# A change to a kernel

A Trainium2 kernel in raw Bass. Each change is traced through the code before it is run; then its result is given, and at the end why.

## The inputs

From the reference program:

~~~python
D_MODEL = 1024
BATCH = 1
SEQ = 128
DEPTH = 2
DEC_BATCH = 1
DEC_SEQ = 512
PAST_LEN = 128
GRID_W = 64
N_MIXERS = 2
N_ATTN_LAYERS = (DEPTH + N_MIXERS - 1) // N_MIXERS
N_POOL_LAYERS = DEPTH // N_MIXERS
N_HEADS = 8
N_KV_HEADS = 2
HEAD_DIM = 128
GROUP = N_HEADS // N_KV_HEADS
QKV_DIM = (N_HEADS + 2 * N_KV_HEADS) * HEAD_DIM
ROPE_AXIS_DIM = HEAD_DIM // 2
ROPE_THETA = 10000.0
Q_BLOCK = 128
POOL_WINDOWS = (2, 4, 8, 16)
N_POOL_GROUPS = 4
POOL_GROUP_DIM = D_MODEL // N_POOL_GROUPS
PEER_HEADS = 8
PEER_N_KEYS = 128
PEER_N_EXPERTS = PEER_N_KEYS * PEER_N_KEYS
PEER_TOPK = 16
PEER_QUERY_DIM = 256
PEER_HALF = PEER_QUERY_DIM // 2
PEER_BLOCK = 128
EPS = 1e-6
kernel_name = "hybrid_dit_gqa_pool_peer_step"
_drawn_inputs = setup_inputs
def setup_inputs(seed: int = 0) -> dict:
    key = jax.random.key(seed)
    ks = jax.random.split(key, 24)
    f32 = jnp.float32
    nrm = lambda k, shp: jax.random.normal(k, shp, f32)
    return {
        "x_prompt": nrm(ks[0], (BATCH, SEQ, D_MODEL)),
        "x_sample": nrm(ks[1], (DEC_BATCH, DEC_SEQ, D_MODEL)),
        "cache_k": nrm(ks[2], (DEC_BATCH, N_ATTN_LAYERS, PAST_LEN, N_KV_HEADS, HEAD_DIM)),
        "cache_v": nrm(ks[3], (DEC_BATCH, N_ATTN_LAYERS, PAST_LEN, N_KV_HEADS, HEAD_DIM)),
        "c": nrm(ks[4], (DEC_BATCH, D_MODEL)),
        "c_ctx": nrm(ks[5], (D_MODEL,)),
        "ada_w": nrm(ks[6], (DEPTH, D_MODEL, 6 * D_MODEL)) * (0.5 * D_MODEL ** -0.5),
        "ada_b": nrm(ks[7], (DEPTH, 6 * D_MODEL)) * 0.02,
        "norm_mix_g": 1.0 + 0.1 * nrm(ks[8], (DEPTH, D_MODEL)),
        "norm_ffn_g": 1.0 + 0.1 * nrm(ks[9], (DEPTH, D_MODEL)),
        "final_norm_g": 1.0 + 0.1 * nrm(ks[10], (D_MODEL,)),
        "attn_w_qkv": nrm(ks[11], (N_ATTN_LAYERS, D_MODEL, QKV_DIM)) * D_MODEL ** -0.5,
        "attn_q_norm_g": 1.0 + 0.1 * nrm(ks[12], (N_ATTN_LAYERS, HEAD_DIM)),
        "attn_k_norm_g": 1.0 + 0.1 * nrm(ks[13], (N_ATTN_LAYERS, HEAD_DIM)),
        "attn_w_o": nrm(ks[14], (N_ATTN_LAYERS, N_HEADS * HEAD_DIM, D_MODEL)) * (N_HEADS * HEAD_DIM) ** -0.5,
        "pool_w": nrm(ks[15], (N_POOL_LAYERS, N_POOL_GROUPS, POOL_GROUP_DIM, POOL_GROUP_DIM)) * POOL_GROUP_DIM ** -0.5,
        "pool_scale": 1.0 + 0.1 * nrm(ks[16], (N_POOL_LAYERS, D_MODEL)),
        "peer_wq": nrm(ks[17], (DEPTH, D_MODEL, PEER_HEADS * PEER_QUERY_DIM)) * D_MODEL ** -0.5,
        "peer_keys": nrm(ks[18], (DEPTH, PEER_HEADS, 2, PEER_N_KEYS, PEER_HALF)) * PEER_HALF ** -0.5,
        "peer_u": nrm(ks[19], (DEPTH, PEER_N_EXPERTS, D_MODEL)) * D_MODEL ** -0.5,
        "peer_v": nrm(ks[20], (DEPTH, PEER_N_EXPERTS, D_MODEL)),
    }
def setup_inputs(seed=0):
    import zlib
    import numpy as np
    out = dict(_drawn_inputs(seed))
    spreads = {}
    factors = {'attn_q_norm_g': 2.679}
    for name, (base, spread) in spreads.items():
        noise = np.random.default_rng([zlib.crc32(name.encode()), seed]).standard_normal(out[name].shape)
        drawn = base * np.exp(spread * noise) if base else spread * noise
        out[name] = __import__('jax').numpy.asarray(drawn.astype(out[name].dtype))
    for name, factor in factors.items():
        out[name] = (out[name] * factor).astype(out[name].dtype)
    return out
~~~

## The kernel

This version passes the check below. Parts that the changes do not touch are left out, as marked.

~~~python
from contextlib import ExitStack
import numpy as np
import concourse.bass as bass
from concourse import mybir
ALU = mybir.AluOpType
ACT = mybir.ActivationFunctionType
AX = mybir.AxisListType
F32 = mybir.dt.float32
U32 = mybir.dt.uint32
U16 = mybir.dt.uint16
F16 = mybir.dt.float16
P = 128
D = 1024
K = D // P
DEPTH = 2
TS, TP = 512, 128
T = TS + TP
TILES = T // P
# ... lines 19 to 24 left out
PH, NKEY, TOPK = 8, 128, 16
# ... lines 26 to 29 left out
NE = NKEY * NKEY
CH = 512
# ... lines 32 to 37 left out
GT = 2
DT = TILES - GT
TD = DT * P
NG = GT * P
RING = 8
GROUP = 8
GROUPS = NKEY // GROUP
# ... lines 45 to 47 left out
PAIRS = NKEY // 2
# ... lines 49 to 56 left out
UNITS = 2 * TILES
# ... lines 58 to 60 left out
ALL_SLOTS = DT * NSLOT
FIRST_HOT = 3
PER_UNIT = 8
# ... lines 64 to 87 left out
EARLY = [("ada",) + a for a in ADA_FIRST[2:]]
ADA_POOL = [(1, j) for j in range(3 * D // CH, 5 * D // CH)]
def order_of_units():
    def norm(i):
        return [(("norm", i), "A"), (("ntok", i), "A"), (("nrow", i), "A")]
    def ada(some, i):
        return ([(("ada",) + some[i], "A")] if i < len(some) else []) + ([(("adat",) + some[i - 1], "A")] if i else [])
    first = lambda kind, j: ((kind,) + ADA_FIRST[j], "M")
    o = [first("ada", 0), first("ada", 1), first("adat", 0), (("norm", 0), "A"), first("ada", 2), (("ntok", 0), "A"),
         first("adat", 1), first("ada", 3), (("nrow", 0), "N"), first("adat", 2), first("adat", 3)]
    o += [(("proj", NH), "A"), (("proj", NH + 1), "A"), (("hsum", NH), "A"), (("v", 0), "A"), (("hsum", NH + 1), "A")]
    o += [(("v", t), "A") for t in range(1, TILES)]
    for h in range(NH):
        o.append((("proj", h), "A"))
        if h == QG:
            o.append((("qsum", 0), "M"))
        if h == QG + 1:
            o.append((("qtok", 0), "M"))
        o += [(("rot", NH + i), "D") for i in range(NKV)] if h == 0 else [(("rot", h - 1), "D")]
    o += [(("qsum", 1), "M"), (("rot", NH - 1), "D"), (("qtok", 1), "M")]
    n_att = NH * TILES
    for n in range(n_att + 3):
        if n < n_att:
            o.append((("score", n), "A"))
        if n % TILES == 4 and n // TILES < len(ADA_MID):
            o.append((("ada",) + ADA_MID[n // TILES], "M"))
        if n and n % TILES == 0 and n // TILES <= len(ADA_MID):
            o.append((("adat",) + ADA_MID[n // TILES - 1], "M"))
        if n >= 3 and (n - 3) % TILES == TILES - 1:
            o.append((("pv", (n - 3) // TILES), "M"))
        if 2 <= n < n_att + 2:
            o.append((("pt", n - 2), "T"))
    o += [(("wo", m), "D") for m in range(K)]
# ... lines 121 to 128 stand in the diff
    o += norm(4)
    return o
def chunk_at(t, p):
    return p if t % 2 == 0 else 3 - p
def place_of(t, j):
    return chunk_at(t, j)
def half_at(t, p):
    return p if t % 2 == 0 else 1 - p
def route_order(L):
    late = [("ada",) + a for a in ADA_LATER[L]]
    done = []
    def next_ada():
        if len(done) >= len(late):
            return []
        unit = late[len(done)]
        done.append(unit)
        return [unit] + ([("adat",) + done[-2][1:]] if len(done) > 1 else [])
    o = []
    for u in range(-1, UNITS):
        for r in range(PER_UNIT):
            c, part = 2 * u + 2 + r // 4, r % 4
            if c < CHUNKS:
                o.append(("wq", L, c // 4, chunk_at(c // 4, c % 4), part))
                if c and part < 2:
# ... lines 153 to 158 stand in the diff
                o.append(("picks", L, (u - 3) // 2))
            q = PER_UNIT * (u - FIRST_HOT) + r
            if 0 <= q - LAG < ALL_SLOTS:
                g = q - LAG
                o.append(("gates", L, g))
                if g % (NSLOT // 2) == NSLOT // 2 - 1:
# ... lines 165 to 173 stand in the diff
    return o + [("adat",) + late[-1][1:]]
def build(nc, ins, outs):
    xT_d, small_d, const_d, trig_d, ck_d, cv_d, ada_d, qkv_d, wo_d, pw_d, wq_d, keys_d, u_d, v_d, uT_d, vP_d = ins
    y_d, nk_d, nv_d = outs
    ORDER = order_of_units()
    A, Dn, Tn, Mn, Nn = {}, {}, {}, {}, {}
    BEFORE, R, R_END = {}, {}, {}
    for name, cls in ORDER:
        if cls == "X":
            BEFORE[name[1]] = len(A)
            for unit in route_order(name[1]):
                if unit[0] in ("ada", "adat"):
                    R[unit] = len(R)
                if unit[0] == "wq" and unit[4] == 3:
                    R[unit[0:4]] = len(R)
            R_END[name[1]] = len(R)
            continue
        table = {"A": A, "D": Dn, "T": Tn, "M": Mn, "N": Nn}[cls]
        table[name] = len(table)
    chunks = [(("ada",) + a, ("ada",) + a) for a in ADA_FIRST[:2]]
    chunks += [(("qkv", 2), ("v", TILES - 1)), (("qkv", 0), ("proj", 3)), (("qkv", 1), ("proj", 7))]
    chunks += [(("ada",) + a, ("ada",) + a) for a in ADA_MID]
    chunks += [(("wo", 0), ("wo", 3)), (("wo", 1), ("wo", 7))]
    LAST_LOAD, SHARED = {}, {}
    for L in range(DEPTH):
        if L:
            chunks += [(("pool",), ("pool", K - 1)), (("ada",) + ADA_POOL[-1], ("ada",) + ADA_POOL[-1])]
        held = None
        for unit in route_order(L):
            if unit[0] == "wq" and unit[4]:
                continue
            if unit[0] == "wq" and held == unit[3]:
                SHARED[unit[0:4]] = chunks[-1][0]
                chunks[-1] = (chunks[-1][0], unit[0:4])
            elif unit[0] == "wq":
                chunks.append((unit[0:4], unit[0:4]))
                held = unit[3]
            elif unit[0] == "ada":
                chunks.append((unit, unit))
                held = None
        LAST_LOAD[len(chunks) - 1] = L
    CN = {c[0]: n for n, c in enumerate(chunks)}
    for unit, first_use in SHARED.items():
        CN[unit] = CN[first_use]
# ... lines 218 to 223 left out
    for unit, first_use in SHARED.items():
        HALVES[unit] = HALVES[first_use]
    SECOND = {}
    for L in range(DEPTH):
        for unit in route_order(L):
            if unit[0] == "wq" and unit[4] == 1:
                SECOND[unit[0:4]] = len(SECOND) + 1
    with ExitStack() as ctx:
        def sb(name, shape, dt=F32, where=None):
            return (where or ctx).enter_context(nc.sbuf_tensor(name, shape, dt))
# ... lines 234 to 237 left out
        gates_d = nc.dram_tensor("gates_scratch", [TD // TB, P, NKEY, TB], F32).ap()
        xT = sb("xT", [P, K, T])
        with ExitStack() as plain:
            hT = sb("hT", [P, K, T], where=plain)
# ... lines 242 to 261 left out
        with ExitStack() as front:
            std = sb("std", [P, T], where=front)
            keys = sb("keys", [P, HP, NKEY], where=front)
            adar = sb("adar", [P, 2, CH], where=front)
            wch = sb("wch", [P, 2, K * CH], where=front)
            with ExitStack() as att:
# ... lines 268 to 274 left out
                with ExitStack() as plain:
                    headw = sb("headw", [P, 10 * T], where=plain)
# ... lines 277 to 281 left out
                with ExitStack() as wide:
# ... lines 283 to 295 left out
            ow_split = [split_pair(headr, b) for b in range(2)]
            PT = sq[:, :, :].rearrange("p k t -> p (k t)").rearrange("p (b j q) -> p b j q", b=2, j=KT)
            with ExitStack() as rt:
                gbuf = sb("gbuf", [P, 2, NKEY, TB], where=rt)
                hot = sb("hot", [P, SLOTS, HOT, 2, P], F16, where=rt)
                parts = sb("parts", [P, SLOTS, 2, HOT, P], F16, where=rt)
                mask = sb("mask", [P, 2, HALF, TOPK, TOPK], F16, where=rt)
                against = sb("against", [P, 2, TOPK * TOPK], F16, where=rt)
                ci16 = sb("ci16", [P, HALF * TOPK], U16, where=rt)
                sc = sb("sc", [P, SCR, 4, NKEY], where=rt)
                sc2 = sb("sc2", [P, 8, NKEY], where=rt)
                cand = sb("cand", [P, HALF, CANDS], where=rt)
                top = sb("top", [P, 2, HALF, TOPK], where=rt)
                topi = sb("topi", [P, 2, HALF, TOPK], U32, where=rt)
                topf = sb("topf", [P, 2, HALF, TOPK], where=rt)
                csv = sb("csv", [P, HALF, TOPK], where=rt)
                csi = sb("csi", [P, HALF, TOPK], U32, where=rt)
                pick = sb("pick", [P, 3, HALF * TOPK], U16, where=rt)
                low4 = sb("low4", [P, HALF * TOPK], U16, where=rt)
                pair = sb("pair", [P, P, 2], F16, where=rt)
                i12 = sb("i12", [P, 2, 2, PH * TOPK], where=rt)
                gt = sb("gt", [P, 2, PH * TOPK], where=rt)
                qTt = sb("qTt", [P, CH], where=rt)
            with ExitStack() as pl:
                pads = sb("pads", [P, K, PW], where=pl)
# ... lines 321 to 326 stand in the diff
                uraw = sb("uraw", [P, 2, 2 * D], where=dn)
                vraw = sb("vraw", [P, 2, 2 * D], where=dn)
                uh = sb("uh", [P, 2, D], F32R, where=dn)
                ul = sb("ul", [P, 2, D], F32R, where=dn)
                vh = sb("vh", [P, 2, D], F32R, where=dn)
                vl = sb("vl", [P, 2, D], F32R, where=dn)
                wt = sb("wt", [P, 2, TD], where=dn)
                wh = sb("wh", [P, 2, TD], F32R, where=dn)
                wl = sb("wl", [P, 2, TD], F32R, where=dn)
        qtok = std[:, 0:CH]
        high = std[:, CH:CH + P].bitcast(F16).rearrange("p (b t) -> p b t", b=2)
        low = aval[:, :].rearrange("p (b t) -> p b t", b=2)
        zeros = bankD[0][:, 896:896 + HALF * TOPK]
        lowp = bankD[0][:, 768:768 + P]
        num16 = actg[:, :].bitcast(F16).rearrange("p (t j two) -> p t j two", j=2, two=2)
        early_buf = [qT[:, :, :].rearrange("p h t -> p (h t)")[:, i * K * CH:(i + 1) * K * CH] for i in range(len(EARLY))]
        wflat = wch[:, :, :].rearrange("p b n -> p (b n)")
        ngp = TD // TB * 4 * TB
        gp = [wflat[:, i * ngp:(i + 1) * ngp].rearrange("p (b i t) -> p b i t", i=4, t=TB) for i in range(2)]
        rowsB = wflat[:, 2 * ngp:2 * ngp + (RING - TILES) * D].rearrange("p (r d) -> p r d", d=D)
        acc = wflat[:, 2 * K * CH - GT * D:2 * K * CH].rearrange("p (t d) -> p t d", d=D)
        hrows = hT[:, :, :].rearrange("p k t -> p (k t)").rearrange("p (r d) -> p r d", d=D)
        row_buf = [hrows[:, j, :] if j < TILES else rowsB[:, j - TILES, :] for j in range(RING)]
        own = [A[("nrow", 2 * L + 1)] % 2 for L in range(DEPTH)]
        ring = [[bankA[1 - own[L]][:, 512 * i:512 * (i + 1)] for i in range(2)] for L in range(DEPTH)]
        turned = [bankA[own[L]][:, 0:512] for L in range(DEPTH)]
        scored = [bankA[own[L]][:, 512:1024] for L in range(DEPTH)]
        htok_bank = [[bankA[own[L]], bankD[1]] for L in range(DEPTH)]
# ... lines 355 to 361 stand in the diff
        const_ready = sem("const_ready")
        x_ready = [sem(f"x_ready{i}") for i in range(XCUT)]
        att_in = sem("att_in")
        keys_ready = sem("keys_ready")
        pads_zeroed = sem("pads_zeroed")
        half_ready = [sem(f"half_ready{i}") for i in range(2)]
        q_half = sem("q_half")
        chunk_ready = [sem(f"chunk_ready{i}") for i in range(2)]
        early_ready = [sem(f"early_ready{i}") for i in range(len(EARLY))]
        adap_ready = [sem(f"adap_ready{i}") for i in range(len(ADA_POOL) - 1)]
        row_ready = [sem(f"row_ready{i}") for i in range(RING)]
        a_full = sem("a_full")
        a_free = sem("a_free")
        d_full = sem("d_full")
        d_free = sem("d_free")
        t_full = sem("t_full")
        t_free = sem("t_free")
        m_full = sem("m_full")
        m_free = sem("m_free")
        r_full = sem("r_full")
        r_free = sem("r_free")
        qT_full = sem("qT_full")
        qT_copied = sem("qT_copied")
        cond_ready = sem("cond_ready")
        cs_zeroed = sem("cs_zeroed")
# ... lines 387 to 406 left out
        mask_ready = sem("mask_ready")
# ... lines 408 to 432 left out
        vl_ready = sem("vl_ready")
        a_done = sem("a_done")
# ... lines 435 to 438 left out
        v_done = sem("v_done")
        htok_full = sem("htok_full")
        htok_ready = sem("htok_ready")
        yt_act = sem("yt_act")
# ... lines 443 to 445 left out
        idx_ready = sem("idx_ready")
# ... lines 447 to 483 left out
        def _(sp):
            def source(name):
                if name[0] == "ada":
                    return ada_d[name[1], name[2]]
                if name[0] == "qkv":
                    return qkv_d[name[1]]
                if name[0] == "wo":
                    return wo_d[name[1]]
                if name[0] == "wq":
                    return wq_d[name[1], name[3]]
                return pw_d
            def load_u(L, p, slot):
                sp.dma_start(uraw[:, slot, :], uT_d[L, bass.ds(p, 1)].rearrange("o p n -> (o p) n")
                             ).then_inc(uraw_ready[slot], 16)
            def load_v(L, p, slot):
                sp.dma_start(vraw[:, slot, :], vP_d[L, bass.ds(p, 1)].rearrange("o p n -> (o p) n")
                             ).then_inc(vraw_ready[slot], 16)
            def load_gates(e, slot):
                sp.dma_start(wflat[:, slot * ngp:(slot + 1) * ngp].rearrange("p (b n) -> p b n", n=4 * TB),
                             gates_d[:, :, bass.ds(e, 4), :].rearrange("b p i t -> p b (i t)")
                             ).then_inc(gp_ready[slot], 16)
            def expert_loads(L):
                def group(g, last=False):
                    for p in range(GROUP // 2):
                        q = g * GROUP + (2 * p + L * NKEY)
                        if not (last and p >= 2):
                            sp.wait_ge(ul_ready, q + (2 + 2))
                            load_u(L, g * (GROUP // 2) + (p + 2), p % 2)
                            sp.wait_ge(vl_ready, q + (2 + 2))
                            load_v(L, g * (GROUP // 2) + (p + 2), p % 2)
                        if p % 2 and not last:
                            sp.wait_ge(wm_ready, q + (2 + 4))
                            load_gates(g * GROUP + (2 * p + 6), p // 2)
                sp.wait_ge(stored[1], 16 * ((L + 1) * DT + 1))
# ... lines 518 to 521 left out
                sp.wait_ge(stored[0], 16 * ((L + 1) * DT + 1))
                sp.wait_ge(r_full, R_END[L])
                load_gates(0, 0)
                load_gates(4, 1)
                with sp.Fori(0, GROUPS - 1) as g:
                    group(g)
                group(GROUPS - 1, last=True)
            for i in range(2):
                sp.sem_inc(stored[i], 16)
            sp.dma_start(small[:, :], small_d).then_inc(small_ready, 16)
            for n, (name, last) in enumerate(chunks):
                if name[0] == "wq" and chunks[n - 2][0][0] == "wq":
                    sp.wait_ge(q_half, SECOND[chunks[n - 2][1]])
                    sp.dma_start(wch[:, n % 2, 0:K * CH // 2], source(name)[:, 0:K * CH // 2]).then_inc(half_ready[n % 2], 16)
                if n >= 2 and name != ("pool",):
                    u = chunks[n - 2][1]
                    if u in A:
                        sp.wait_ge(a_full, A[u] + 1)
                    elif u in R:
                        sp.wait_ge(r_full, R[u] + 1)
                    elif u in Mn:
                        sp.wait_ge(m_full, Mn[u] + 1)
                    else:
                        sp.wait_ge(d_full, Dn[u] + 1)
                src = source(name)
                if name[0] == "wq":
                    if chunks[n - 2][0][0] != "wq":
                        sp.dma_start(wch[:, n % 2, 0:K * CH // 2], src[:, 0:K * CH // 2]).then_inc(half_ready[n % 2], 16)
                    sp.dma_start(wch[:, n % 2, K * CH // 2:K * CH], src[:, K * CH // 2:K * CH]).then_inc(chunk_ready[n % 2], 16)
                else:
                    sp.dma_start(wch[:, n % 2, 0:src.shape[1]], src).then_inc(chunk_ready[n % 2], 16)
                if n == 1:
                    sp.dma_start(const[:, :], const_d).then_inc(const_ready, 16)
                    for i in range(XCUT):
                        sp.dma_start(xT[:, i * XK:(i + 1) * XK, :], xT_d[:, i * XK:(i + 1) * XK, :]).then_inc(x_ready[i], 16)
                    for i, unit in enumerate(EARLY):
                        sp.dma_start(early_buf[i], source(unit)).then_inc(early_ready[i], 16)
                if name == ("qkv", 0):
                    sp.dma_start(trig[:, :, :], trig_d).then_inc(att_in, 16)
                    sp.dma_start(kA[:, :, 0:P], ck_d).then_inc(att_in, 16)
                    sp.dma_start(vA[:, 0, :], cv_d).then_inc(att_in, 16)
                    sp.dma_start(keys[:, :, :], keys_d[0]).then_inc(keys_ready, 16)
                if name == ("wo", 1):
                    sp.wait_ge(rope_done, NH + NKV)
# ... lines 566 to 578 stand in the diff
                sp.wait_ge(y_ready, k + 1)
                sp.dma_start(y_d[:, k, :], hT[:, k, :]).then_inc(out_done, 16)
            sp.wait_ge(out_done, (2 + K) * 16)
        @block.gpsimd
        def _(pool):
            for u in range(QFIRST):
                pool.wait_ge(whi_ready, u + 1)
                hi, lo = split_parts(u)
                pool.tensor_tensor(lo, split_source(u), hi.bitcast(F32), ALU.subtract).then_inc(wlo_first, 1)
            for L in range(DEPTH):
                if L == 1:
                    pool.wait_ge(d_full, Dn[("ob", 0, K - 1)] + 1)
                    pool.memset(pads[:, :, 0:PAD], 0.0)
                    pool.memset(pads[:, :, PAD + TS:3 * PAD + TS], 0.0)
                    pool.memset(pads[:, :, PW - PAD:PW], 0.0).then_inc(pads_zeroed, 1)
                m3 = mask[:, :, :, :, :].rearrange("p c t a k -> p (c t) (a k)")
                def weigh(s, c):
                    v = L * UNITS + s
                    if c == 0:
                        pool.wait_ge(mask_ready, v + 1)
                    last = pool.tensor_tensor(
                        mask[:, c, :, :, :], mask[:, c, :, :, :],
                        topf[:, c, :, :].unsqueeze(3).to_broadcast([P, HALF, TOPK, TOPK]), ALU.mult)
                    if c:
                        last.then_inc(mask_scaled, 1)
                def fold_eight(s):
                    pool.wait_ge(mask_scaled, L * UNITS + s + 1)
                    pool.tensor_tensor(m3[:, :, 0:8 * TOPK], m3[:, :, 0:8 * TOPK], m3[:, :, 8 * TOPK:16 * TOPK], ALU.add
                                       ).then_inc(mask_folded, 1)
                def fold_rest(s):
                    n = L * (UNITS - 1) + s
# ... lines 610 to 630 left out
                    pool.indirect_dma_start(
                        out=row_buf[slot], out_offset=None, in_=table.rearrange("l e d -> (l e) d"),
                        in_offset=bass.IndirectOffsetOnAxis(ap=idxc[:, g % 2, slot:slot + 1], axis=0),
                    ).then_inc(row_ready[slot], 16)
                def gather_ring(table, i, it, g):
                    pool.wait_ge(rows_free, it * ROWS + (g * RING + 1))
                    rows_of = bass.ds(i * ROWS + g * RING, RING) if not isinstance(i, int) else slice(
                        i * ROWS + g * RING, i * ROWS + (g + 1) * RING)
                    pool.tensor_copy(idxc[:, g % 2, :], idx[:, rows_of]).then_inc(idx_copied, 1)
                    pool.wait_ge(idx_copied, it * (ROWS // RING) + (g + 1))
                    pool.sem_inc(pool_passed, 1)
                    for j in range(RING):
                        pool.wait_ge(rows_free, it * ROWS + (g * RING + j + 1))
                        pool.sem_inc(pool_passed, 1)
                        gather(table, j, g)
                for u in range(UNITS):
                    for r in range(PER_UNIT):
                        if u and r < 2:
                            weigh(u - 1, r)
                        if u and r == 2:
                            fold_eight(u - 1)
                        if u and r == 3:
                            fold_rest(u - 1)
                        g = PER_UNIT * (u - FIRST_HOT) + r
                        if 0 <= g < ALL_SLOTS:
# ... lines 656 to 662 stand in the diff
                pool.wait_ge(r_full, R_END[L])
                pool.wait_ge(idx_ready, (L + 1) * GT)
                with pool.Fori(0, ITERS) as i:
                    for g in range(ROWS // RING):
                        gather_ring(u_d, i, i + L * 2 * ITERS, g)
                with pool.Fori(0, ITERS) as i:
                    for g in range(ROWS // RING):
                        gather_ring(v_d, i, i + (L * 2 + 1) * ITERS, g)
        @block.scalar
        def _(act):
            act.wait_ge(small_ready, 16)
            act.wait_ge(cs_zeroed, 1)
            act.activation(cs[:, :, 0:2], small[:, O_C:O_C + 2 * K].rearrange("p (k c) -> p k c", c=2),
                           ACT.Silu).then_inc(cond_ready, 1)
            def keep_turned(u):
                act.wait_ge(qT_full, u + 1)
                act.copy(qTt[:, :], turned[u // CHUNKS]).then_inc(qT_copied, 1)
            def keep_scores(u):
                if u >= SCR:
                    act.wait_ge(sc_used, u - SCR + 1)
                act.wait_ge(sc_full, u + 1)
                act.copy(sc[:, u % SCR, :, :], scored[u // CHUNKS].rearrange("p (c n) -> p c n", n=NKEY)).then_inc(sc_copied, 1)
            def exponent(L, t):
                act.wait_ge(gexp_in, L * TILES + t + 1)
                act.activation(gt[:, t % 2, :], gt[:, t % 2, :], ACT.Exp).then_inc(gexp_out, 1)
# ... lines 688 to 695 left out
            def keep_gates(L, g):
                G, t, half = L * ALL_SLOTS + g, g // NSLOT, g // (NSLOT // 2) % 2
                if g % (NSLOT // 2) == 0:
                    act.wait_ge(stored[half], 16 * (L * DT + t + 1))
                for b in range(2):
                    n = g % (NSLOT // 2) * HOT + b * HH
                    act.wait_ge(g_full, G * 2 + b + 1)
                    act.activation(gbuf[:, half, :, n:n + HH],
                                   bankD[1][:, b * 512:(b + 1) * 512].rearrange("p (t i) -> p i t", i=NKEY),
                                   ACT.Copy, scale=1.0 / GSCALE).then_inc(g_out, 1)
            def store_gates(L, t, half):
                n = (L * DT + t) * 2 + half
                act.wait_ge(g_out, (n + 1) * (TB // HH))
                act.dma_start(gates_d[2 * t + half], gbuf[:, half, :, :]).then_inc(stored[half], 16)
            def route(L):
                for name in route_order(L):
# ... lines 712 to 728 left out
                    elif kind == "ada":
# ... lines 730 to 738 left out
                    elif kind == "htok":
                        act.wait_ge(stored[0], 16 * ((L + 1) * DT + 1))
                        act.copy(hh[:, :, :], hT[:, :, 0:TD]).then_inc(split_h, 1)
                        for j in range(GT):
                            act.wait_ge(htok_full, L * GT + j + 1)
                            act.copy(htok[:, j, :], htok_bank[L][j][:, :]).then_inc(htok_ready, 1)
                exponent(L, TILES - 1)
            def experts(L):
                def split_u(q, b, c, n):
                    act.wait_ge(a_done, q + 1)
                    act.sem_inc(act_passed, 1)
                    act.wait_ge(uraw_ready[b], n * 16 + 16)
                    act.copy(uh[:, c, :], uraw[:, b, c * D:(c + 1) * D]).then_inc(uh_ready, 1)
                def group(g, last=False):
                    for c in range(GROUP):
                        q = g * GROUP + (c + L * NKEY)
# ... lines 755 to 758 left out
                        act.wait_ge(a_done, q + 3)
# ... lines 760 to 769 left out
                for c in range(2):
                    split_u(L * NKEY + c, 0, c, L * (PAIRS // 2))
# ... lines 772 to 779 left out
                act.wait_ge(v_done, (L + 1) * NKEY + 2)
                act.copy(ytok[:, 0, :], ybank[0][:, :]).then_inc(yt_act, 1)
                act.copy(ytok[:, 2, :], ybank[2][:, :]).then_inc(yt_act, 1)
# ... lines 783 to 786 left out
            def shift(i):
                L, half = divmod(i, 2)
                for k in range(K):
                    act.wait_ge(scaled, i * K + k + 1)
                    dst = [hhi[:, k, a:b] for a, b in SEGS] if i == 0 else [pads[:, k, q0:q1] if i == 2 else hT[:, k, a:b] for (a, b), (q0, q1) in zip(SEGS, PSEG)]
                    for c, (a, b) in enumerate(SEGS):
                        last = act.activation(dst[c], hT[:, k, a:b], ACT.Identity,
# ... lines 794 to 798 left out
            for name, cls in ORDER:
# ... lines 800 to 836 left out
                if kind == "ada":
# ... lines 838 to 899 left out
        def _(v):
# ... lines 901 to 928 left out
            def norm(i):
# ... lines 930 to 943 left out
                for k in range(K):
                    for c, (a, b) in enumerate(((0, T),) if i == 4 else SEGS):
                        gain = small[:, O_G + 4 * K + k:O_G + 4 * K + k + 1] if i == 4 else amod[:, L, n, k, c:c + 1]
                        last = v.scalar_tensor_tensor(out=hT[:, k, a:b], in0=xT[:, k, a:b], scalar=gain,
                                                      in1=row[:, a:b], op0=ALU.mult, op1=ALU.mult)
                    last.then_inc(y_ready if i == 4 else scaled, 1)
                if i == 0:
                    for k in range(K):
                        v.wait_ge(h_ready, k + 1)
                        for c, (a, b) in enumerate(SEGS):
                            last = v.scalar_tensor_tensor(out=hlo[:, k, a:b], in0=hT[:, k, a:b],
                                                          scalar=mod[:, 0, 0, k, c:c + 1], in1=hhi[:, k, a:b].bitcast(F32),
                                                          op0=ALU.add, op1=ALU.subtract)
                        last.then_inc(hlo_ready, 1)
            def weight_rest(u):
                v.wait_ge(whi_ready, u + 1)
                hi, lo = split_parts(u)
                v.tensor_tensor(lo, split_source(u), hi.bitcast(F32), ALU.subtract).then_inc(wlo_ready, 1)
            def head_rest(h):
                v.wait_ge(ohi_ready, h + 1)
                v.tensor_tensor(olo[:, h, :], OT[:, h, :], ohi[:, h, :].bitcast(F32), ALU.subtract).then_inc(olo_ready, 1)
# ... lines 965 to 1057 left out
            def pooling():
                v.wait_ge(pads_zeroed, 1)
                edge = C_RT
                for j, win in enumerate(WINDOWS):
# ... lines 1062 to 1071 left out
                    for a, b in PSEG:
                        sides = [(a - half, half, edge)]
                        if half > 1:
                            sides.append((b - win + 1, half - 1, edge + half))
# ... lines 1076 to 1080 left out
                    for c, (a, b) in enumerate(SEGS):
                        q0, q1 = PSEG[c]
                        last = v.scalar_tensor_tensor(out=sq[:, 2 * j:2 * j + 2, a:b], in0=cur[:, :, q0 - half:q1 - half],
                                                      scalar=1.0 / win, in1=centre[:, :, q0:q1],
                                                      op0=ALU.mult, op1=ALU.subtract)
# ... lines 1086 to 1091 left out
            def routing(L):
                by_tile = lambda x: x[:, :].rearrange("p (s t) -> p t s", t=GT)
                heads = lambda x: x.rearrange("p (h k) -> p h k", k=TOPK)
                def search(t, p):
                    hf = half_at(t, p)
                    u0 = (L * TILES + t) * 4 + 2 * p
                    s = L * UNITS + 2 * t + p
                    unit = 2 * t + p
                    found = [0] * 8
                    ops = [0]
                    def between():
                        n = ops[0]
                        ops[0] += 1
                        if FIRST_HOT <= unit < FIRST_HOT + 2 * DT:
                            if unit % 2 and n == 0:
                                gate_numbers((unit - FIRST_HOT) // 2)
                            if unit % 2 and n == 3:
                                gate_rests((unit - FIRST_HOT) // 2)
                            if unit % 2 and n == 6:
                                gate_pairs()
                            i, r = divmod(n, PACE)
                            if r == 4 and i < PER_UNIT:
                                one_hots(PER_UNIT * (unit - FIRST_HOT) + i)
                            if r == 1 and 1 <= i <= PER_UNIT:
                                low_part(PER_UNIT * (unit - FIRST_HOT) + i - 1)
                        if t and p == 0:
                            if n == 24:
                                v.wait_ge(gexp_out, L * TILES + t)
                                sums.append(mark(v.tensor_reduce(gsum, heads(gt[:, (t - 1) % 2, :]), AX.X, ALU.add)))
                            if n == 30:
                                v.wait_ge(step, sums[-1])
                                sums.append(mark(v.reciprocal(gsum, gsum)))
# ... lines 1124 to 1197 left out
                    last = v.tensor_tensor(heads(gt[:, t % 2, hf * n:(hf + 1) * n]), csv[:, :, :],
                                           gpeak.unsqueeze(2).to_broadcast([P, HALF, TOPK]), ALU.subtract)
# ... lines 1200 to 1214 left out
                    if L and t >= DT:
                        v.tensor_scalar(base, topi[:, 0, :, 0:1], float(L * NKEY), None, ALU.add)
# ... lines 1217 to 1220 left out
                    v.tensor_tensor(topf[:, 0, :, 1:TOPK], topi[:, 0, :, 1:TOPK], topi[:, 0, :, 0:TOPK - 1], ALU.subtract)
                    v.wait_ge(step, within)
                    v.tensor_tensor(mask[:, 1, :, :, :], by_row(pick[:, 2, :]), per_row(against[:, 1, :]), ALU.is_equal
                                    ).then_inc(mask_ready, 1)
                def share(t):
                    g3 = heads(gt[:, t % 2, :])
                    out = g3 if t < DT else heads(by_tile(gate)[:, t - DT, :])
# ... lines 1228 to 1234 left out
                def row_numbers(t):
                    i1, i2 = i12[:, t % 2, 0, :], i12[:, t % 2, 1, :]
                    v.wait_ge(mask_done, L * UNITS + 2 * t + 2)
                    v.scalar_tensor_tensor(out=by_tile(idx)[:, t - DT, :], in0=i1, scalar=float(NKEY), in1=i2,
                                           op0=ALU.mult, op1=ALU.add).then_inc(idx_ready, 1)
                def gate_numbers(t):
                    v.wait_ge(pickT_full, t + 1 + L * DT)
                    v.tensor_copy(num16[:, :, :, :],
                                  bankD[0][:, 0:2 * P].rearrange("p (j t) -> p t j", j=2).unsqueeze(3).to_broadcast([P, P, 2, 2]))
                    sums.append(mark(v.tensor_scalar(high[:, t % 2, :], bankD[0][:, 2 * P:3 * P], GSCALE, None, ALU.mult)))
                def gate_rests(t):
                    v.wait_ge(step, sums[-1])
                    v.scalar_tensor_tensor(out=low[:, t % 2, :], in0=bankD[0][:, 2 * P:3 * P], scalar=GSCALE,
                                           in1=high[:, t % 2, :], op0=ALU.mult, op1=ALU.subtract).then_inc(pickT_ready, 1)
                    v.wait_ge(pickT_ready, t + 1 + L * DT)
                    sums.append(mark(v.tensor_copy(pair[:, :, :], low[:, t % 2, :].unsqueeze(2).to_broadcast([P, P, 2]))))
                def gate_pairs():
                    v.wait_ge(step, sums[-1])
                    sums.append(mark(v.tensor_scalar(lowp.bitcast(U32), pair[:, :, :].bitcast(U32).rearrange("p t one -> p (t one)"),
                                                     0, None, ALU.bitwise_or)))
                def one_hots(g):
                    G = L * ALL_SLOTS + g
                    t0 = g % NSLOT * HOT
                    if g % NSLOT == 0:
                        v.wait_ge(pickT_ready, g // NSLOT + 1 + L * DT)
# ... lines 1260 to 1284 left out
                for c, rows in enumerate((first_of, iota[:, 0:TOPK])):
# ... lines 1286 to 1293 left out
                v.wait_ge(mask_ready, (L + 1) * UNITS)
# ... lines 1295 to 1298 left out
                v.wait_ge(mask_scaled, (L + 1) * UNITS)
# ... lines 1300 to 1309 left out
                v.wait_ge(idx_ready, (L + 1) * GT)
                v.wait_ge(routed, (L + 1) * TILES)
            def experts(L):
                def split_u(q, b, c):
                    v.wait_ge(uh_ready, q + 1)
                    v.tensor_tensor(ul[:, c, :], uraw[:, b, c * D:(c + 1) * D], uh[:, c, :].bitcast(F32), ALU.subtract
                                    ).then_inc(ul_ready, 1)
                def u_row(g, r):
                    n = (g + L * 2 * ITERS) * (ROWS // RING) + r // RING
                    v.wait_ge(row_ready[r % RING], n * 16 + 16)
                    v.tensor_tensor_reduce(out=row_buf[r % RING], in0=row_buf[r % RING], in1=htok[:, r % GT, :],
                                           scale=1.0, scalar=0.0, op0=ALU.mult, op1=ALU.add,
                                           accum_out=a8[:, r:r + 1]).then_inc(rows_free, 1)
                def v_row(g, r):
# ... lines 1324 to 1326 left out
                    v.scalar_tensor_tensor(out=acc[:, r % GT, :], in0=row_buf[r % RING], scalar=a8[:, r:r + 1],
                                           in1=acc[:, r % GT, :], op0=ALU.mult, op1=ALU.add).then_inc(rows_free, 1)
                def group(g, row, last=False):
                    for c in range(GROUP):
                        q = g * GROUP + (c + L * NKEY)
# ... lines 1332 to 1337 left out
                        v.tensor_tensor(vl[:, c % 2, :], vraw[:, b, c % 2 * D:(c % 2 + 1) * D],
                                        vh[:, c % 2, :].bitcast(F32), ALU.subtract).then_inc(vl_ready, 1)
                        v.wait_ge(wh_ready, q + 1)
                        v.tensor_tensor(wl[:, c % 2, :], wt[:, c % 2, :], wh[:, c % 2, :].bitcast(F32), ALU.subtract
# ... lines 1342 to 1350 left out
                for c in range(2):
                    split_u(L * NKEY + c, 0, c)
                v.wait_ge(htok_ready, (L + 1) * GT)
# ... lines 1354 to 1381 left out
                v.wait_ge(v_done, (L + 1) * NKEY + 2)
                v.tensor_copy(ytok[:, 1, :], ybank[1][:, :]).then_inc(yt_dve, 1)
# ... lines 1384 to 1390 left out
            v.sem_inc(vl_ready, 2)
# ... lines 1392 to 1409 left out
        def _(pe):
            def chunk(name, cols=CH):
                if name[1:] in ADA_POOL[:-1]:
                    i = ADA_POOL.index(name[1:])
                    pe.wait_ge(adap_ready[i], 16)
                    return adap[:, i, :].rearrange("p (k n) -> p k n", n=cols)
# ... lines 1416 to 1425 left out
            def keep_warm(n):
                for i in range(n):
                    pe.matmul(bankD[1][:, 512:1024], ident, const[:, 0:512], start=True, stop=True)
# ... lines 1429 to 1461 left out
            def picks(L, t):
# ... lines 1463 to 1465 left out
                pe.wait_ge(mask_done, L * UNITS + 2 * t + 2)
                if L * DT + t:
                    pe.wait_ge(pickT_ready, L * DT + t)
# ... lines 1469 to 1471 left out
            def route(L):
                for name in route_order(L):
                    kind = name[0]
                    if kind in ("ada", "adat"):
# ... lines 1476 to 1478 left out
                    if kind == "wq":
# ... lines 1480 to 1490 left out
                        for k in range(2 * part, 2 * part + 2):
                            if t == 0 and name[3] == 0:
                                pe.wait_ge(h_ready, (1 + 2 * L) * K + k + 1)
                            last = pe.matmul(bank, hT[:, k, t * P:(t + 1) * P], rows[:, k, :], start=k == 0, stop=k == K - 1)
# ... lines 1495 to 1506 left out
                    elif kind == "ada":
# ... lines 1508 to 1513 left out
                    elif kind == "adat":
                        pe.wait_ge(r_free, R[("ada",) + name[1:]] + 1)
# ... lines 1516 to 1519 left out
                    elif kind == "htok":
                        pe.wait_ge(g_out, (L + 1) * ALL_SLOTS * 2)
                        pe.wait_ge(sc_copied, (L + 1) * CHUNKS)
                        for j in range(GT):
                            for m in range(K):
                                last = pe.transpose(htok_bank[L][j][:, m * P:(m + 1) * P],
                                                    hT[:, m, (DT + j) * P:(DT + j + 1) * P], ident)
                            last.then_inc(htok_full, 1)
            def experts(L):
                def scan(q, c):
                    pe.wait_ge(gelu_ready, q + 1)
                    pe.wait_ge(ul_ready, q + 3)
                    for k in range(K):
                        hi, lo = uh[:, c, k * P:(k + 1) * P], ul[:, c, k * P:(k + 1) * P]
                        pe.matmul(abank[c], hi, hh[:, k, :], start=k == 0, stop=False)
                        pe.matmul(abank[c], hi, hl[:, k, :], start=False, stop=False)
                        last = pe.matmul(abank[c], lo, hh[:, k, :], start=False, stop=k == K - 1)
                    last.then_inc(a_done, 1)
                def spread(q, c, first, final):
                    pe.wait_ge(vl_ready, q + 3)
                    pe.wait_ge(wl_ready, q + 3)
                    for t in range(DT):
                        hi, lo = wh[:, c, t * P:(t + 1) * P], wl[:, c, t * P:(t + 1) * P]
                        for a in range(0, D, 512):
                            y = ybank[t][:, a:a + 512]
                            pe.matmul(y, hi, vh[:, c, a:a + 512], start=first, stop=False)
                            pe.matmul(y, hi, vl[:, c, a:a + 512], start=False, stop=False)
                            last = pe.matmul(y, lo, vh[:, c, a:a + 512], start=False, stop=final)
                    last.then_inc(v_done, 1)
                def group(g, first=False, last=False):
                    for c in range(GROUP):
                        q = g * GROUP + (c + L * NKEY)
                        if not (last and c == GROUP - 1):
# ... lines 1553 to 1561 stand in the diff
                scan(L * NKEY, 0)
                group(0, first=True)
                with pe.Fori(1, GROUPS - 1) as g:
                    group(g)
                group(GROUPS - 1, last=True)
            def first_high_parts(bank0, bank1):
                pe.wait_ge(whi_ready, 2)
                hi0, lo0 = split_parts(0)
                hi1, lo1 = split_parts(1)
                for k in range(K):
                    pe.wait_ge(h_ready, k + 1)
                    for bank, w, first in ((bank0, hi0, k == 0), (bank1, hi1, k == 0), (bank0, lo0, False)):
                        if w is lo0 and k == 0:
                            pe.wait_ge(wlo_first, 1)
                        for i in range(2):
                            pe.matmul(bank[:, i * 512:i * 512 + TH], w[:, k, :], hhi[:, k, i * TH:(i + 1) * TH],
                                      start=first, stop=False)
                pe.wait_ge(wlo_first, 2)
                for k in range(K):
                    for i in range(2):
                        pe.matmul(bank1[:, i * 512:i * 512 + TH], lo1[:, k, :], hhi[:, k, i * TH:(i + 1) * TH],
                                  start=False, stop=False)
            def high_part(c, bank):
                u = split_of(c)
                pe.wait_ge(whi_ready, u + 1)
# ... lines 1587 to 1602 left out
            pe.sem_inc(a_done, 2)
            pe.sem_inc(v_done, 2)
            for name, cls in ORDER:
# ... lines 1606 to 1613 left out
                if kind in ("ntok", "nrow") and name[1] in (1, 3):
                    keep_warm(1)
# ... lines 1616 to 1621 left out
                if kind == "ada":
# ... lines 1623 to 1630 left out
                elif kind == "adat":
                    if cls == "M":
                        pe.wait_ge(m_free, Mn[("ada",) + name[1:]] + 1)
                    else:
                        pe.wait_ge(a_free, A[("ada",) + name[1:]] + 1)
# ... lines 1636 to 1687 left out
                elif kind == "v":
                    t = name[1]
                    y = bank[:, 0:NKV * HD]
                    for k in range(K):
# ... lines 1692 to 1696 left out
                        tok = slice(t * P, (t + 1) * P)
# ... lines 1698 to 1746 left out
                elif kind == "ob":
# ... lines 1748 to 1752 left out
                    for t in range(TILES):
                        src = ytok[:, t, m * P:(m + 1) * P] if t < DT else acc[:, t - DT, m * P:(m + 1) * P]
# ... lines 1755 to 1764 left out
                if kind == "nrow" and name[1] in (1, 3):
                    keep_warm(2)
# ... lines 1767 to 1795 left out
def kernel(x_prompt, x_sample, cache_k, cache_v, c, c_ctx, ada_w, ada_b, norm_mix_g, norm_ffn_g,
# ... lines 1797 to 1814 left out
    ada = np.stack([rows(w, CH) for w in arr["ada_w"]])
# ... lines 1816 to 1819 left out
    keys = np.ascontiguousarray(arr["peer_keys"].reshape(DEPTH, HP, NKEY, P).transpose(0, 3, 1, 2))
# ... lines 1821 to 1824 left out
    ins = dict(xT=xT, small=small, const=const, trig=trig, ck=ck, cv=cv, ada=ada, qkv=qkv, wo=wo, pw=pw,
# ... lines 1826 to 1836 left out
~~~

## The check

Each version is built for the chip and then run in the instruction-level simulator with its race detector on. The run must end, and the outputs must be finite and agree with the reference within bounds. A version can fail by a data race, a semaphore race, a deadlock, NaN or inf, wrong values, a read of memory that it has not written, or a refusal by the build. The simulator fills memory that was never written with NaN and refuses most reads of bytes that still belong to an earlier tile. The race detector takes semaphore waits and drains, with what follows from them, as order. Queue order serves between TensorE's matmuls and transposes, except in the row-tile case below; on another engine it does not order a compute instruction's write after an earlier compute instruction's read, whatever the distance. It also counts as data races, when nothing orders them, two engines on one PSUM bank and 32-partition quadrant, reads included; two matmuls from different row tiles of one tiling mode into one bank and quadrant; and two Pool instructions in which different Q7 cores both read or both write the same 16 partitions, the cores being counted from each operand's start partition. A wait on an engine's compute instruction covers its earlier compute instructions. Most reads of SBUF or PSUM bytes last written under another tensor's name are refused, padding included.

## Change 1, to the kernel above

~~~diff
--- before.py
+++ after.py
@@ -121,8 +121,9 @@
     for L in range(DEPTH):
         if L:
             o += norm(2)
-            for i in range(len(ADA_POOL) + 1):
-                o += [(("pool", m), "D") for m in range(2 * i, min(2 * i + 2, K))] + ada(ADA_POOL, i)
+            o += ada(ADA_POOL, 0) + ada(ADA_POOL, 1)
+            for i in range(2, len(ADA_POOL) + 2):
+                o += [(("pool", m), "D") for m in range(2 * i - 4, 2 * i - 2)] + (ada(ADA_POOL, i) if i <= len(ADA_POOL) else [])
         o += norm(2 * L + 1)
         o += [(("experts", L), "X")]
         o += [(("ob", L, m), "D") for m in range(K)]
@@ -153,6 +154,8 @@
                     o.append((("turn", "score")[part], L, c - 1))
             elif c == CHUNKS and part < 2:
                 o.append((("turn", "score")[part], L, c - 1))
+            if u == UNITS - 1 and r == 4:
+                o.append(("htok", L))
             if u % 2 == 0 and u >= 2 and r == 3:
                 o.append(("exp", L, u // 2 - 1))
             if u % 2 and 3 <= u < 2 * DT + 3 and r == 0:
@@ -165,9 +168,7 @@
                     o.append(("store", L, g // NSLOT, g // (NSLOT // 2) % 2))
             if 0 <= q - AHEAD < ALL_SLOTS:
                 o.append(("rest", L, q - AHEAD))
-            if u == UNITS - 1 and r == 4:
-                o.append(("htok", L))
-            if FIRST_HOT <= u < UNITS - 1 and r == PER_UNIT - 1 and (L == 0 or u % 2 and u > FIRST_HOT):
+            if L == 0 and 4 <= u < UNITS - 1 and r == PER_UNIT - 1 or u == UNITS - 1 and r % 2:
                 o += next_ada()
     while len(done) < len(late):
         o += next_ada()
@@ -321,6 +322,8 @@
                 win2 = sb("win2", [P, 2, 2, PW], where=pl)
                 adap = sb("adap", [P, len(ADA_POOL) - 1, K * CH], where=pl)
             with ExitStack() as dn:
+                with ExitStack() as plain:
+                    ytok = sb("ytok", [P, DT, D], where=plain)
                 hh = sb("hh", [P, K, TD], F32R, where=dn)
                 hl = sb("hl", [P, K, TD], F32R, where=dn)
                 htok = sb("htok", [P, GT, D], where=dn)
@@ -355,7 +358,6 @@
         iotap = bankD[0][:, 512:512 + P // 2]
         gsum = bankD[0][:, 512 + P:512 + P + PH]
         gpeak = bankD[0][:, 512 + P + PH:512 + P + PH + HALF]
-        ytok = uraw[:, :, :].rearrange("p s d -> p (s d)")[:, 0:DT * D].rearrange("p (t d) -> p t d", d=D)
         abank = [bankA[0][:, 512 * i:512 * i + TD] for i in range(2)]
         ybank = [bankA[1], bankD[0], bankD[1]]
         small_ready = sem("small_ready")
@@ -566,13 +568,14 @@
                     sp.dma_start(nk_d, kP[:, :, :]).then_inc(out_done, 16)
                     sp.wait_ge(a_free, A[("v", TILES - 1)] + 1)
                     sp.dma_start(nv_d, vP[:, :]).then_inc(out_done, 16)
-                if name == ("pool",):
-                    for i, unit in enumerate(ADA_POOL[:-1]):
-                        sp.dma_start(adap[:, i, :], source(("ada",) + unit)).then_inc(adap_ready[i], 16)
                 if n in LAST_LOAD:
                     L = LAST_LOAD[n]
                     expert_loads(L)
                     if L == 0:
+                        sp.wait_ge(vl_ready, NKEY + 2)
+                        sp.wait_ge(a_done, NKEY + 2)
+                        for i, unit in enumerate(ADA_POOL[:-1]):
+                            sp.dma_start(adap[:, i, :], source(("ada",) + unit)).then_inc(adap_ready[i], 16)
                         sp.wait_ge(d_full, Dn[("ob", 0, K - 1)] + 1)
                         sp.dma_start(keys[:, :, :], keys_d[1]).then_inc(keys_ready, 16)
             for k in range(K):
@@ -656,7 +659,9 @@
                             high_part(g)
                 pool.wait_ge(split_h, L + 1)
                 for k in range(K):
-                    last = pool.tensor_tensor(hl[:, k, :], hT[:, k, 0:TD], hh[:, k, :].bitcast(F32), ALU.subtract)
+                    for t in range(DT):
+                        cut = slice(t * P, (t + 1) * P)
+                        last = pool.tensor_tensor(hl[:, k, cut], hT[:, k, cut], hh[:, k, cut].bitcast(F32), ALU.subtract)
                 last.then_inc(h_split, 1)
                 pool.wait_ge(h_split, L + 1)
                 pool.wait_ge(htok_full, (L + 1) * GT)
@@ -1553,9 +1558,9 @@
                             scan(q + 1, (c + 1) % 2)
                         spread(q, c % 2, first and c == 0, last and c == GROUP - 1)
                 pe.wait_ge(htok_ready, (L + 1) * GT)
+                pe.wait_ge(mask_ready, (L + 1) * UNITS)
+                keep_warm(4)
                 pe.wait_ge(h_split, L + 1)
-                pe.wait_ge(idx_ready, (L + 1) * GT)
-                keep_warm(3)
                 pe.wait_ge(split_h, L + 1)
                 pe.wait_ge(a_free, BEFORE[L])
                 pe.wait_ge(r_free, R_END[L])
~~~

### Trace

1. The hunks, in order:
   - `order_of_units`: `ada(ADA_POOL, 0)` and `(…, 1)` now precede the pool units.
   - `route_order`: `htok` moves ahead of `exp`, `picks`, `gates` and `rest`.
   - `route_order`: the `next_ada` condition changes.
   - `ytok` becomes its own tensor in a closed inner stack before `hh`; its alias on `uraw` goes.
   - SP: the three `adap` loads move from the `("pool",)` chunk to after `expert_loads(0)`, behind `vl_ready` and `a_done`.
   - Pool: the `hl` subtraction is cut by tile.
   - PE `experts`: the `idx_ready` wait goes, a `mask_ready` wait comes, and `keep_warm` is 4.

2. Unit order. `ADA_POOL` is j = 6..9, four units. The new code gives ada6; ada7, adat6. Then i=2: pool 0,1, ada8, adat7. i=3: pool 2,3, ada9, adat8. i=4: pool 4,5, adat9. i=5: pool 6,7 only. Every unit occurs once. The count of "A" units before each `nrow` is unchanged, so `own` keeps its parity. Chunks `("pool",)` and ada9 lie in opposite `wch` slots, and their successors wait on `Dn[("pool", 7)]` and `A[ada9]`. Relative order does not matter there.

3. `next_ada`. For L=0 the trips are u=4..8 at r=7, then u=9 at r=1,3,5,7. For L=1 only u=9 has them. The last `wq` has c=19 at u=8, so L=1's ada chunks follow all `wq`. Can the half loads break? A `wq` whose n-2 is `wq` waits `q_half` at `SECOND[...]`. One whose n-2 is ada takes its first half after the full wait. `CN`, `SHARED`, `R` and `SECOND` are all built from the same `route_order`. An ada over a `wq` slot waits `r_full` at `R[u]+1`. The counts follow the list.

4. An ada after `htok` on PE: `ring` lies in `bankA[1 - own[L]]`, `htok_bank` in `bankA[own[L]]` and `bankD[1]`. The banks are disjoint, and leftover adas already ran after `htok` before the change.

5. `htok` position. It is emitted at u=9, r=4. PE there waits `g_out` at `(L+1)*ALL_SLOTS*2`, so every `gates` unit must already be in the list. Per tile there are two units of eight slots, so NSLOT is 16 and ALL_SLOTS 48. At u=9, r=4, q = 8*6+4 = 52. The last gates, g=47, are emitted at q = 47+LAG. With LAG up to 4 that is r=3 or earlier, and the move changes nothing. With LAG=5 the last gates stand at this same step, now behind `htok`, and PE would wait for its own later matmuls. The value of LAG is in left-out lines. ACT's `stored[0]` wait concerns half 0, whose last gates are g=39 at q=39+LAG, well before. This stays an open risk.

6. `ytok` space. It is 3*1024*4 = 12288 bytes per partition. `hh` is 8*384*4 = 12288. After the inner stack closes, `hh` takes the same bytes, so later tensors keep their offsets and nothing grows.

7. Who may still use `hh` when `ytok` is written? ACT waits `v_done` at `(L+1)*NKEY + 2`, the last `spread`. All scans precede it on PE. Pool's read of `hh` is closed by PE's `h_split` wait before the first scan. DVE has the same `v_done` wait for `ytok[:, 1, :]`. The three rows are written as `ytok` and read as `ytok` by the `ob` transposes. The next `hh` write is in L=1's route, after `ob`. No name mismatch arises.

8. `adap` overlap. With windows up to 16 a PAD of 8 fits the slices, so PW = 672 (the definition is left out). `pads` takes 21504 bytes, `win2` 10752, so `adap` covers 32256..81408. In the expert stack: `hh` 0..12288, `hl` to 24576, `htok` to 32768, `uraw` to 49152, `vraw` to 65536, `uh` to 73728, `ul` to 81920, `vh` beyond. The loads therefore hit the last 512 bytes of `htok`, and `uraw`, `vraw`, `uh`, and most of `ul`.

9. Are those finished? `vl_ready` starts at 2, so NKEY+2 = 130 is the 128th `vl`: all reads of `vraw` by DVE are over, and ACT's `vh` copies precede the corresponding `vl`. `a_done` also starts at 2; 130 is the 128th scan, ending PE reads of `uh` and `ul`. Each scan waits `ul_ready`, which ends both engines' reads of `uraw`. `htok` is read by DVE in `u_row`; the Pool order puts all u gathers before all v gathers, and DVE's earlier work is covered by the last `vl` wait. `ytok` at 0..12288 is outside `adap`, which explains leaving `uraw`. `vh`, `vl` and the weights still in use by the last `spread` lie above 81920.

10. Can `adap` be damaged before PE reads it? `pads` memsets go to 0..21504. No new `uraw` load occurs until L=1, and the `ob` work writes elsewhere in the printed lines. PE waits `adap_ready[i]` at 16, one semaphore per slot. Before it issues them SP waits for no result of these loads, so no circle forms. Neither semaphore can pass 130 from another increment before L=1.

11. Pool cut: 8*3 operations of 128 columns cover `[0, 384)` of each k, all SBUF operands. The last carries `h_split`, and a wait on it covers the earlier ones.

12. PE waits. Did `idx_ready` protect PSUM? DVE keeps `gsum`, `gpeak` and others in `bankD[0]`. `keep_warm` writes only `bankD[1][:, 512:1024]`, whose ACT reads end by `g_out` and `htok_ready`. `scan` waits `ul_ready` at q+3, an increment from DVE's `experts`, which follows `routing(L)` and its own `idx_ready` wait. So all routing use of `bankD[0]` is ordered before the first scan and hence before `spread`. The bank rule in the Trainium skill's page "PSUM — Partial Sum Buffer" (two engines on one bank and quadrant collide) is respected.

13. The new `mask_ready` wait at `(L+1)*UNITS` needs DVE's last search, which needs scores PE issued earlier and Pool folds. The last ten increments are all due, so no circle.

14. Weighing. The riskiest new access is the `adap` load over `uh`, `ul`, `uraw`, `vraw` and the end of `htok`; `sp.wait_ge(a_done, NKEY + 2)` with the `vl_ready` wait closes it. The remaining doubt is the moved `htok` against LAG: a value of 5 would deadlock. No printed line shows such a value, so a pass is the forecast.

Verdict before the run: it passes the check (chance of passing: 72 in 100).

### Result

The version passed the check. It also gave the right result on a Trainium2 chip.

## Why change 1 passed

A near version failed with a data race:

~~~text
RaceCondition: Single-core race (core 0)
WRITE(uraw) without proper synchronization with prior op WRITE(adap) that updates adap_ready0 to 16, but this WRITE only waited on adap_ready0 >= 0. The prior op is SDMA packets on HWDGE queue of SP (qSPDynamicHW) engines 0,1,2,3,4,5,6,7,8,9,10,11,12,13,14,15 (#231 on engine 0).
Prior Instruction I-268 :  SP DMACopy wait:S[a_done]>=130 out=[dt.float32@adap_set:[[12288, 128], [1, 4096]]] in=[dt.float32@in_ada_set+9437184:[[4096, 128], [1, 4096]]] queue=qSPDynamicHW mode=Copy oob_is_err=True cce_op=AluOpType.bypass single_packet=False ant_dge_precooked=True  update:S[adap_ready0]+=16
[cut]
~~~

From that version to this one:

~~~diff
--- before.py
+++ after.py
@@ -323,4 +323,6 @@
                 adap = sb("adap", [P, len(ADA_POOL) - 1, K * CH], where=pl)
             with ExitStack() as dn:
+                with ExitStack() as plain:
+                    ytok = sb("ytok", [P, DT, D], where=plain)
                 hh = sb("hh", [P, K, TD], F32R, where=dn)
                 hl = sb("hl", [P, K, TD], F32R, where=dn)
@@ -357,5 +359,4 @@
         gsum = bankD[0][:, 512 + P:512 + P + PH]
         gpeak = bankD[0][:, 512 + P + PH:512 + P + PH + HALF]
-        ytok = uraw[:, :, :].rearrange("p s d -> p (s d)")[:, 0:DT * D].rearrange("p (t d) -> p t d", d=D)
         abank = [bankA[0][:, 512 * i:512 * i + TD] for i in range(2)]
         ybank = [bankA[1], bankD[0], bankD[1]]
~~~

The riskiest access is the early load of `adap`, issued by SP after `sp.wait_ge(vl_ready, NKEY + 2)` and `sp.wait_ge(a_done, NKEY + 2)`. Those waits retire the expert reads of the raw buffers and of `uh` and `ul`. They do not retire the later copies into `ytok`, which ACT and DVE make after `v_done`.

In the near version `ytok` was a view of the first 12288 bytes of `uraw`. With PAD 8 (its value is not printed) `adap` starts at byte 32256 of the region and `uraw` at 32768, so the first of its three 16384-byte slots lies under that view. The message names this pair: WRITE(uraw) against the prior WRITE(adap) that updates `adap_ready0`, with no wait on it. SP waits for neither copy, and neither copier waits for `adap_ready`.

Here `ytok` is its own tensor at bytes 0 to 12288, the bytes that `hh` takes, and below `adap`. The copies wait for `v_done` at `(L+1)*NKEY + 2`, after the last scans that read `hh`. Pool clears `pads` over those bytes only after `Dn[("ob", 0, K - 1)] + 1`, when the reads of `ytok` are over. The deciding rule is the check's: writes by two agents to the same bytes need order between them, from waits or drains; here, for these tensors in SBUF, separate bytes remove the pair.

The trace in hindsight. The forecast was right. Steps 6 to 10 decided it: the offsets, the two waits at 130, and the remark that `ytok` at 0..12288 is outside `adap`. Step 5 left the value of LAG open; the pass in the simulator and on the chip settles that the moved `htok` does not hang there. Step 8 assumed PAD 8, step 4 assumed leftover `ada` units from an unprinted `ADA_LATER`, and step 9 relied on left-out DVE and ACT lines for the reads of `htok` and `vraw`; the clean run agrees with them but does not print them.

To carry over. When a load is moved earlier into bytes shared with another phase's buffers, list every later write through aliases of those buffers, not only the reads that the new waits cover.
